# Reordering the Strassen–Winograd gate/up products per FFN unit, with a separate weight path for the first full unit

A Trainium2 kernel in Tile, reviewed for correctness before it was run.

## The reference

~~~python
import numpy as np
import jax, jax.numpy as jnp
from jax import lax
D_MODEL = 2048
BATCH = 1
SEQ = 512
DEPTH = 1
D_MIX = D_MODEL
GLA_HEADS = 4
GLA_DK = 64
GLA_DV = 128
GLA_GATE_RANK = 16
GLA_GATE_NORMALIZER = 16.0
HGRN_HEADS = 4
HGRN_DK = 128
HGRN_DV = 128
MLA_HEADS = 8
MLA_Q_RANK = 512
MLA_KV_RANK = 512
MLA_NOPE = 128
MLA_ROPE = 64
MLA_DV = 128
ROPE_THETA = 10000.0
D_FF = -(-8 * D_MODEL // (3 * 256)) * 256
CHUNK = 64
Q_BLOCK = 128
EPS = 1e-6
IN_SIZES = (
    GLA_HEADS * GLA_DK,
    GLA_HEADS * GLA_DK,
    GLA_HEADS * GLA_DV,
    GLA_GATE_RANK,
    GLA_HEADS * GLA_DV,
    HGRN_HEADS * HGRN_DK,
    HGRN_HEADS * HGRN_DK,
    HGRN_HEADS * HGRN_DV,
    HGRN_HEADS * HGRN_DV,
    MLA_Q_RANK,
    MLA_KV_RANK,
    MLA_ROPE,
)
D_IN = sum(IN_SIZES)
kernel_name = "hybrid_gla_hgrn2_mla_sandwich_trunk"
def rms_norm(x, gain):
    xf = x.astype(jnp.float32)
    y = xf * lax.rsqrt(jnp.mean(xf * xf, axis=-1, keepdims=True) + EPS)
    return (y * gain.astype(jnp.float32)).astype(x.dtype)
def gated_head_norm(o, gate, gain):
    B, S, H, dv = o.shape
    y = rms_norm(o, gain) * jax.nn.silu(gate.reshape(B, S, H, dv))
    return y.reshape(B, S, H * dv)
def heads(t, n):
    B, S, _ = t.shape
    return t.reshape(B, S, n, -1).transpose(0, 2, 1, 3)
def chunk_gated_linear_attention(q, k, v, log_g, scale):
    B, H, T, dk = q.shape
    dv = v.shape[-1]
    n = T // CHUNK
    def to_chunks(t):
        return t.astype(jnp.float32).reshape(B, H, n, CHUNK, t.shape[-1]).transpose(2, 0, 1, 3, 4)
    qc, kc, vc, gc = to_chunks(q) * scale, to_chunks(k), to_chunks(v), to_chunks(log_g)
    causal = jnp.tril(jnp.ones((CHUNK, CHUNK), dtype=bool))
    def step(S, inp):
        qi, ki, vi, gi = inp
        b = jnp.cumsum(gi, axis=-2)
        diff = b[..., :, None, :] - b[..., None, :, :]
        decay = jnp.exp(jnp.where(causal[:, :, None], diff, -jnp.inf))
        A = jnp.einsum('bhid,bhijd,bhjd->bhij', qi, decay, ki)
        o = A @ vi + jnp.einsum('bhid,bhde->bhie', qi * jnp.exp(b), S)
        b_last = b[..., -1:, :]
        S = jnp.exp(b_last[..., 0, :])[..., None] * S + jnp.einsum(
            'bhjd,bhje->bhde', ki * jnp.exp(b_last - b), vi)
        return S, o
    S0 = jnp.zeros((B, H, dk, dv), jnp.float32)
    _, o = lax.scan(step, S0, (qc, kc, vc, gc))
    return o.transpose(1, 2, 0, 3, 4).reshape(B, H, T, dv)
def apply_rope(x, cos, sin):
    xf = x.astype(jnp.float32)
    x1, x2 = jnp.split(xf, 2, axis=-1)
    y = jnp.concatenate([x1 * cos - x2 * sin, x2 * cos + x1 * sin], axis=-1)
    return y.astype(x.dtype)
def causal_mla_attention(q_nope, q_pe, k_nope, k_pe, v):
    B, H, T, dn = q_nope.shape
    dv = v.shape[-1]
    nb = T // Q_BLOCK
    scale = (MLA_NOPE + MLA_ROPE) ** -0.5
    qn = q_nope.reshape(B, H, nb, Q_BLOCK, dn).transpose(2, 0, 1, 3, 4)
    qp = q_pe.reshape(B, H, nb, Q_BLOCK, MLA_ROPE).transpose(2, 0, 1, 3, 4)
    starts = jnp.arange(nb, dtype=jnp.int32) * Q_BLOCK
    key_idx = jnp.arange(T, dtype=jnp.int32)
    def block(args):
        qn_b, qp_b, start = args
        s = (jnp.einsum('bhqd,bhkd->bhqk', qn_b, k_nope)
             + jnp.einsum('bhqr,bkr->bhqk', qp_b, k_pe)).astype(jnp.float32) * scale
        q_idx = start + jnp.arange(Q_BLOCK, dtype=jnp.int32)
        s = jnp.where(key_idx[None, :] <= q_idx[:, None], s, -jnp.inf)
        p = jax.nn.softmax(s, axis=-1).astype(v.dtype)
        return jnp.einsum('bhqk,bhkd->bhqd', p, v)
    o = lax.map(block, (qn, qp, starts))
    return o.transpose(1, 0, 3, 2, 4).reshape(B, T, H, dv)
def hybrid_mixer(h, cos, sin, lb, w_in, gla_gate_w2, gla_gate_b, gla_out_norm, hgrn_out_norm,
                 mla_q_norm, mla_wq_b, mla_kv_norm, mla_wkv_b, mla_out_norm, w_out):
    B, S, _ = h.shape
    proj = h @ w_in
    split_at = [int(c) for c in np.cumsum(IN_SIZES)[:-1]]
    (gq, gk, gv, g_low, g_out, hq, hf, hi, h_out, qc, kvc, kpe) = jnp.split(proj, split_at, axis=-1)
    log_a = jax.nn.log_sigmoid((g_low @ gla_gate_w2 + gla_gate_b).astype(jnp.float32)) / GLA_GATE_NORMALIZER
    o_gla = chunk_gated_linear_attention(heads(gq, GLA_HEADS), heads(gk, GLA_HEADS), heads(gv, GLA_HEADS),
                                         heads(log_a, GLA_HEADS), GLA_DK ** -0.5)
    y_gla = gated_head_norm(o_gla.transpose(0, 2, 1, 3).astype(h.dtype), g_out, gla_out_norm)
    log_f = jnp.logaddexp(jnp.log(lb), jnp.log1p(-lb) + jax.nn.log_sigmoid(hf.astype(jnp.float32)))
    k_h = 1.0 - jnp.exp(log_f)
    o_hg = chunk_gated_linear_attention(heads(jax.nn.silu(hq), HGRN_HEADS), heads(k_h, HGRN_HEADS),
                                        heads(hi, HGRN_HEADS), heads(log_f, HGRN_HEADS), 1.0)
    y_hg = gated_head_norm(o_hg.transpose(0, 2, 1, 3).astype(h.dtype), h_out, hgrn_out_norm)
    q = (rms_norm(qc, mla_q_norm) @ mla_wq_b).reshape(B, S, MLA_HEADS, MLA_NOPE + MLA_ROPE)
    q_nope, q_pe = q[..., :MLA_NOPE], apply_rope(q[..., MLA_NOPE:], cos[:, :, None, :], sin[:, :, None, :])
    kv = (rms_norm(kvc, mla_kv_norm) @ mla_wkv_b).reshape(B, S, MLA_HEADS, MLA_NOPE + MLA_DV)
    k_nope, v = kv[..., :MLA_NOPE], kv[..., MLA_NOPE:]
    k_pe = apply_rope(kpe, cos, sin)
    o_mla = causal_mla_attention(q_nope.transpose(0, 2, 1, 3), q_pe.transpose(0, 2, 1, 3),
                                 k_nope.transpose(0, 2, 1, 3), k_pe, v.transpose(0, 2, 1, 3))
    y_mla = rms_norm(o_mla.reshape(B, S, MLA_HEADS * MLA_DV), mla_out_norm)
    return jnp.concatenate([y_gla, y_hg, y_mla], axis=-1) @ w_out
def setup_inputs(seed: int = 0) -> dict:
    key = jax.random.key(seed)
    ks = jax.random.split(key, 24)
    L = DEPTH
    def w(k, shape, fan_in):
        return jax.random.normal(k, shape, jnp.float32) * fan_in ** -0.5
    def gain(k, shape):
        return 1.0 + 0.02 * jax.random.normal(k, shape, jnp.float32)
    return {
        "x": jax.random.normal(ks[0], (BATCH, SEQ, D_MODEL), jnp.float32),
        "positions": jnp.broadcast_to(jnp.arange(SEQ, dtype=jnp.int32), (BATCH, SEQ)),
        "attn_pre_norm": gain(ks[1], (L, D_MODEL)),
        "w_in": w(ks[2], (L, D_MODEL, D_IN), D_MODEL),
        "gla_gate_w2": w(ks[3], (L, GLA_GATE_RANK, GLA_HEADS * GLA_DK), GLA_GATE_RANK),
        "gla_gate_b": 0.1 * jax.random.normal(ks[4], (L, GLA_HEADS * GLA_DK), jnp.float32),
        "gla_out_norm": gain(ks[5], (L, GLA_DV)),
        "hgrn_lb_logits": 0.5 * jax.random.normal(ks[6], (L, HGRN_HEADS * HGRN_DK), jnp.float32),
        "hgrn_out_norm": gain(ks[7], (L, HGRN_DV)),
        "mla_q_norm": gain(ks[8], (L, MLA_Q_RANK)),
        "mla_wq_b": w(ks[9], (L, MLA_Q_RANK, MLA_HEADS * (MLA_NOPE + MLA_ROPE)), MLA_Q_RANK),
        "mla_kv_norm": gain(ks[10], (L, MLA_KV_RANK)),
        "mla_wkv_b": w(ks[11], (L, MLA_KV_RANK, MLA_HEADS * (MLA_NOPE + MLA_DV)), MLA_KV_RANK),
        "mla_out_norm": gain(ks[12], (L, MLA_HEADS * MLA_DV)),
        "w_out": w(ks[13], (L, D_MIX, D_MODEL), D_MIX),
        "attn_post_norm": gain(ks[14], (L, D_MODEL)),
        "ffn_pre_norm": gain(ks[15], (L, D_MODEL)),
        "w_gate": w(ks[16], (L, D_MODEL, D_FF), D_MODEL),
        "w_up": w(ks[17], (L, D_MODEL, D_FF), D_MODEL),
        "w_down": w(ks[18], (L, D_FF, D_MODEL), D_FF),
        "ffn_post_norm": gain(ks[19], (L, D_MODEL)),
    }
def reference(x, positions, attn_pre_norm, w_in, gla_gate_w2, gla_gate_b, gla_out_norm,
              hgrn_lb_logits, hgrn_out_norm, mla_q_norm, mla_wq_b, mla_kv_norm, mla_wkv_b,
              mla_out_norm, w_out, attn_post_norm, ffn_pre_norm, w_gate, w_up, w_down, ffn_post_norm):
    inv_freq = ROPE_THETA ** (-jnp.arange(0, MLA_ROPE, 2, dtype=jnp.float32) / MLA_ROPE)
    ang = positions.astype(jnp.float32)[..., None] * inv_freq
    cos, sin = jnp.cos(ang), jnp.sin(ang)
    cs = jnp.cumsum(jax.nn.softmax(hgrn_lb_logits.astype(jnp.float32), axis=0), axis=0)
    lower_bounds = cs - cs[0]
    for l in range(DEPTH):
        h = rms_norm(x, attn_pre_norm[l])
        m = hybrid_mixer(h, cos, sin, lower_bounds[l], w_in[l], gla_gate_w2[l], gla_gate_b[l],
                         gla_out_norm[l], hgrn_out_norm[l], mla_q_norm[l], mla_wq_b[l],
                         mla_kv_norm[l], mla_wkv_b[l], mla_out_norm[l], w_out[l])
        x = x + rms_norm(m, attn_post_norm[l])
        u = rms_norm(x, ffn_pre_norm[l])
        f = (jax.nn.silu(u @ w_gate[l]) * (u @ w_up[l])) @ w_down[l]
        x = x + rms_norm(f, ffn_post_norm[l])
    return x
_first_inputs = setup_inputs
def setup_inputs(seed=0):
    import zlib
    import numpy as np
    out = dict(_first_inputs(seed))
    spreads = {}
    factors = {'gla_gate_b': 4.463,
     'gla_out_norm': 8.0,
     'hgrn_out_norm': 8.0,
     'mla_q_norm': 4.387,
     'mla_kv_norm': 2.777,
     'mla_out_norm': 4.098,
     'attn_post_norm': 3.382,
     'ffn_pre_norm': 3.308,
     'ffn_post_norm': 5.052}
    for name, (base, spread) in spreads.items():
        noise = np.random.default_rng([zlib.crc32(name.encode()), seed]).standard_normal(out[name].shape)
        drawn = base * np.exp(spread * noise) if base else spread * noise
        out[name] = __import__('jax').numpy.asarray(drawn.astype(out[name].dtype))
    for name, factor in factors.items():
        out[name] = (out[name] * factor).astype(out[name].dtype)
    return out
_narrow_inputs = setup_inputs
def setup_inputs(seed=0):
    out = dict(_narrow_inputs(seed))
    wider = {'gla_out_norm': 4.1, 'hgrn_out_norm': 4.55, 'mla_out_norm': 3.97, 'ffn_post_norm': 4.0}
    for name, times in wider.items():
        mean = out[name].mean()
        out[name] = (mean + times * (out[name] - mean)).astype(out[name].dtype)
    return out
_drawn_inputs = setup_inputs
def setup_inputs(seed=0):
    import zlib
    import numpy as np
    out = dict(_drawn_inputs(seed))
    spreads = {}
    factors = {}
    for name, (base, spread) in spreads.items():
        noise = np.random.default_rng([zlib.crc32(name.encode()), seed]).standard_normal(out[name].shape)
        drawn = base * np.exp(spread * noise) if base else spread * noise
        out[name] = __import__('jax').numpy.asarray(drawn.astype(out[name].dtype))
    for name, factor in factors.items():
        out[name] = (out[name] * factor).astype(out[name].dtype)
    return out
~~~

## The kernel before

This version passed the check below.

Parts that the change does not touch are left out, as marked.

~~~python
from contextlib import ExitStack
import numpy as np
import concourse.bass as bass
import concourse.tile as tile
from concourse import mybir
F32 = mybir.dt.float32
F32R = mybir.dt.float32r
I32 = mybir.dt.int32
U8 = mybir.dt.uint8
AF = mybir.ActivationFunctionType
ALU = mybir.AluOpType
PSUM = bass.MemoryType.PSUM
P = 128
S = 512
D = 2048
KT = D // P
DFF = 5632
FT = DFF // P
EPS = 1e-6
NTT = S // P
NU = 62
NMIX = 15
NR = 3
NEA = 8
NPRE = 24
NUNIT = FT // 4
GPRE = NPRE // 4
LOGEXP = "natural_log_exp_and_others"
NPOOL = 16
NWARM = 8
NROW = DFF * D // 4 // 2048
LEVELS = (64, 32, 16, 8, 4, 2, 1)
O_GQ, O_GK, O_GV, O_GLOW, O_GOUT = 0, 256, 512, 1024, 1040
O_HQ, O_HF, O_HI, O_HOUT = 1552, 2064, 2576, 3088
O_QC, O_KVC, O_KPE = 3600, 4112, 4624
C_PRE, C_POST, C_FFN = 0, 16, 32
C_MQ, C_MKV, C_MO = 48, 52, 56
C_GO, C_HO, C_LB, C_GB = 64, 65, 66, 70
C_INVF, C_SGN = 72, 73
NCC = 74
TWO_PI = 2.0 * np.pi
# ... lines 42 to 49 left out
class Net:
# ... lines 51 to 60 left out
    def u(self, dt=F32):
        return self.U.tile([P, 512], dt, tag="u", name=self.nm("u"))
    def mx(self, dt=F32):
        return self.M.tile([P, 512], dt, tag="m", name=self.nm("m"))
    def sm(self, n=4, dt=F32):
        return self.C.tile([P, 8], dt, tag="small", name=self.nm("sm"), bufs=20)[:, :n]
    def acc(self):
        return self.PA.tile([P, 512], F32, tag="acc", name=self.nm("acc"))
    def aux(self):
        return self.PX.tile([P, 512], F32, tag="aux", name=self.nm("aux"))
    def hp(self, off=40000):
        return self.tc.high_priority(off)
    def wload(self, src, n=1024):
        st = self.R.tile([P, 1024], F32, tag="ws", name=self.nm("ws"), bufs=NR)[:, :n]
        self.nc.sync.dma_start(st, src)
        return st
    def whi(self, st, n=1024):
        h = self.R.tile([P, 1024], F32R, tag="wh", name=self.nm("wh"), bufs=NR)[:, :n]
# ... lines 79 to 84 left out
    def wlo(self, st, h, n=1024, pool=0):
        nc = self.nc
        lo = self.R.tile([P, 1024], F32R, tag="wl", name=self.nm("wl"), bufs=NR)[:, :n]
# ... lines 88 to 200 left out
    def run(self, ctx):
        tc, nc, t = self.tc, self.nc, self.t
        E = ctx.enter_context
        self.C = E(tc.tile_pool(name="cst", bufs=1))
        self.R = E(tc.tile_pool(name="ring", bufs=1))
        self.U = E(tc.tile_pool(name="uni", bufs=NU))
        self.PA = E(tc.tile_pool(name="pacc", bufs=4, space=PSUM))
        self.PX = E(tc.tile_pool(name="paux", bufs=4, space=PSUM))
        nc.scalar.preload_act_table_set(LOGEXP)
        self.consts()
        with tc.tile_pool(name="mix", bufs=NMIX) as self.M:
            c = lambda shape, dt, name: self.M.tile(shape, dt, name=name, bufs=1)
# ... lines 213 to 219 left out
        with tc.tile_pool(name="ec", bufs=1, reuse_waits="tile") as self.EC:
            self.wout()
    def consts(self):
        nc, t = self.nc, self.t
        c = lambda shape, dt, name: self.C.tile(shape, dt, name=name)
# ... lines 225 to 249 left out
    def wfirst(self, src):
        nc = self.nc
        r = [self.R.tile([P, 1024], dt, tag=tag, name=self.nm(tag), bufs=NR)
# ... lines 253 to 264 left out
    def first_blocks(self, w, evac):
# ... lines 266 to 289 left out
        self.rx = self.C.tile([P, NTT], F32, name="rx")
# ... lines 291 to 393 left out
    def prep_lb(self):
        nc = self.nc
        lg = self.col[:, C_LB:C_LB + 4]
        c = lambda n: self.C.tile([P, 4], F32, name=n)
# ... lines 398 to 454 left out
    def gla_group(self, q, k, b, esc, heads, done):
# ... lines 456 to 458 left out
        A = []
# ... lines 460 to 472 left out
        for li, s in enumerate(LEVELS):
# ... lines 474 to 493 left out
            if pair:
                qt = self.qz[self.nqz % len(self.qz)]
                self.nqz += 1
                for h in range(2):
                    hs = slice(64 * h, 64 * h + 64)
                    c3 = lambda ap: ap[hs].rearrange("p (c n) s -> p c n s", c=NTT)
                    nc.vector.tensor_tensor(
                        qt[hs].rearrange("p (c h n s) -> p c h n s", c=NTT, h=2, s=s)[:, :, h],
                        c3(v3(q)[:, :, 1, :]), c3(dv[:, :, 1, :]), op=ALU.mult)
                ps = self.aux()
                for c in range(NTT):
                    mm(ps[:m, c * P:(c + 1) * P], lhsT=kt[:, c * P:c * P + m],
                       rhs=qt[:, c * P:(c + 1) * P], start=True, stop=True)
                pv = [ps[:m].rearrange("p (c h n s) -> p c h n s", c=NTT, h=2, s=s)[:, :, h]
                      for h in range(2)]
            else:
                qt = self.M.tile([P, 256], F32, tag="qt", name=self.nm("qt"), bufs=4)
# ... lines 511 to 513 left out
                for c in range(NTT):
                    mm(ps[:m, c * 64:(c + 1) * 64], lhsT=kt[:, c * P:c * P + m],
                       rhs=qt[:, c * 64:(c + 1) * 64], start=True, stop=True)
                pv = [ps[:m, :256].rearrange("p (c n s) -> p c n s", c=NTT, s=s)]
            nbc = nb // NTT
# ... lines 519 to 544 left out
        for c in range(3):
            for (v, vh, p0, p1, _) in heads:
                mm(ps[p0:p1, c * P:(c + 1) * P], lhsT=kt[:, c * P + p0:c * P + p1],
                   rhs=v[c][:, vh * P:(vh + 1) * P], start=True, stop=True)
        st = self.mx()
        nc.vector.tensor_copy(st[:, :P], ps[:, :P])
# ... lines 551 to 556 left out
        ss = self.sm(NTT * nh)
        for hi, (v, vh, p0, p1, idx) in enumerate(heads):
            ps = self.aux()
            for c in range(NTT):
                cs = slice(c * P, (c + 1) * P)
                mm(ps[:, cs], lhsT=A[hi][:, cs], rhs=v[c][:, vh * P:(vh + 1) * P],
                   start=True, stop=c == 0)
                if c:
                    mm(ps[:, cs], lhsT=e[p0:p1, cs], rhs=st[p0:p1, (c - 1) * P:c * P],
                       start=False, stop=True)
            o = (q, k)[hi]
            nc.scalar.copy(o, ps)
            sq = self.mx()
            nc.scalar.activation(sq, o, AF.Square)
            nc.vector.reduce_sum(ss[:, hi * NTT:(hi + 1) * NTT],
                                 sq.rearrange("p (c e) -> p c e", c=NTT),
                                 axis=mybir.AxisListType.X)
            res.append((idx, o))
        rs = self.rstd(ss, P, NTT * nh)
        for hi, (idx, o) in enumerate(res):
            done.append((idx, o, rs[:, hi * NTT:(hi + 1) * NTT]))
    def rope_tables(self):
        nc, t = self.nc, self.t
        pi = self.mx(I32)
        nc.scalar.dma_start(pi, t["pos"].broadcast_to([P, S]))
        V = nc.vector
# ... lines 583 to 598 left out
        V.tensor_scalar(self.cosT, r, -2.0, 1.0, op0=ALU.mult, op1=ALU.add)
    def rope(self, x, p1, y):
        nc = self.nc
        xs = self.mx()
        for b in range(0, p1, 64):
            nc.scalar.copy(xs[b:b + 32], x[b + 32:b + 64])
            nc.scalar.copy(xs[b + 32:b + 64], x[b:b + 32])
        nc.gpsimd.tensor_tensor(xs[:p1], xs[:p1], self.sinT[:p1], op=ALU.mult)
        nc.vector.tensor_tensor(y[:p1], x[:p1], self.cosT[:p1], op=ALU.mult)
        nc.vector.tensor_tensor(y[:p1], y[:p1], xs[:p1], op=ALU.add)
    def rope_k(self, low):
        nc = self.nc
# ... lines 611 to 614 left out
    def lat_norm(self, xs, c0):
        nc = self.nc
        sqs = []
        for x in xs:
            sq = self.mx()
            nc.scalar.activation(sq, x, AF.Square)
            sqs.append(sq)
        for i in (0, 2):
            nc.vector.tensor_tensor(sqs[i], sqs[i], sqs[i + 1], op=ALU.add)
# ... lines 624 to 627 left out
    def mla(self, qn, kvn, y):
# ... lines 629 to 634 left out
        def prep(h):
            if h % 4 == 0:
                vs[h // 4] = v = []
                def ev_v(tt, ps):
                    o = self.u()
                    nc.scalar.copy(o, ps)
                    v.append(o)
                self.gemm_tm(t["wkvv"], h // 4, kvn, ev_v)
            if h % 2 == 0:
# ... lines 644 to 675 left out
        def scores(h, tt):
# ... lines 677 to 683 left out
            pn = ps[:, :n]
            mm(pn, lhsT=qh[:, ts], rhs=kh[:, :n], start=True, stop=False)
            mm(pn, lhsT=qh[:, ts], rhs=kl[:, :n], start=False, stop=False)
            mm(pn, lhsT=ql[:, ts], rhs=kh[:, :n], start=False, stop=False)
            mm(pn, lhsT=rr[:, ts], rhs=self.kph[:, :n], start=False, stop=False)
            mm(pn, lhsT=rr[rs, ts], rhs=self.kpl[rs, :n], start=False, stop=True)
            s = self.mx()
            m = self.sm(1)
# ... lines 692 to 739 left out
        NUN = 8 * NTT
        for i in range(NUN + 3):
            if i < NUN:
                su[i] = scores(i // NTT, i % NTT)
            if i % NTT == 1 and i // NTT + 2 < 8:
                stage = prep(i // NTT + 2)
                next(stage)
# ... lines 747 to 754 left out
            if 0 <= j < NUN:
                pu[j] = transp(su.pop(j), (j % NTT + 1) * P)
            j = i - 3
            if j >= 0:
                pv(j // NTT, j % NTT, pu.pop(j))
        self.ssum = ssum
    def wout_chunk(self, y, b, kc, ps, ts=slice(0, S)):
# ... lines 762 to 787 left out
    def wout(self):
# ... lines 789 to 791 left out
        with ExitStack() as ea:
            self.M = ea.enter_context(tc.tile_pool(name="ea", bufs=NEA, reuse_waits="tile"))
            with self.hp():
                for b in range(2):
                    for c in range(2):
                        m, q = self.u(), self.mx()
                        nc.scalar.copy(m, self.wps[b][c])
                        nc.vector.tensor_copy(q, p2[b][c])
                        self.ms.append(m)
                        p2[b][c] = q
            with tc.manual_schedule(engines={mybir.EngineType.PE, mybir.EngineType.DVE,
                                             mybir.EngineType.Activation, mybir.EngineType.Pool}):
                self.bridge(p2, ea)
    def gv(self):
        return self.EC.tile([P, 512], F32, tag="g", name=self.nm("g"), bufs=4)
    def bridge(self, q01, ea):
        tc, nc, t, y = self.tc, self.nc, self.t, self.y
        H = (slice(0, 256), slice(256, 512))
        tt_ = nc.vector.tensor_tensor
        x2d, hd, pcd = t["x2d"], t["hd"], t["pcd"]
        ss = self.C.tile([P, 16], F32, name="ss2")
        mss = self.mx()
        ps, rs, sqs = {}, {}, {}
        pre_, post, cur = {}, {}, [0]
        hq = lambda: self.M.tile([P, 256], F32, tag="hq", name=self.nm("hq"), bufs=12)
        rm = [self.EC.tile([P, 256], F32, name=f"rm{i}") for i in range(2)]
        r2 = [self.EC.tile([P, 256], F32, name=f"r2{i}") for i in range(2)]
        def at(d, i, f, *args):
            d.setdefault(i, []).append((f, args))
        def ocolsum():
            rs["o"] = self.colsum([self.ssum])
# ... lines 823 to 851 left out
        def evac(b, hf):
# ... lines 853 to 855 left out
            for c in range(2):
                tt_(m[c], ps[b, hf, 1][c], self.rbm[:, H[hf]], op=ALU.mult)
            for c in range(2):
                tt_(m[c], m[c], ps[b, hf, 0][c], op=ALU.add)
            sqs[b, hf] = []
            for c in range(2):
                sq = hq()
                nc.scalar.activation(sq, self.ms[2 * b + c][:, H[hf]], AF.Square)
                if b < 7:
                    nc.gpsimd.tensor_tensor(mss[:, H[hf]], mss[:, H[hf]], sq, op=ALU.add)
                sqs[b, hf].append(sq)
        def colsum(hf):
            p = self.aux()
            for i in range(2):
                tt = 2 * hf + i
                ws = [mss[:, tt * P:(tt + 1) * P]]
                ws += [q[:, i * P:(i + 1) * P] for q in sqs[7, hf]]
                for j, wq in enumerate(ws):
                    nc.tensor.matmul(p[:, i:i + 1], lhsT=wq, rhs=self.one,
                                     start=j == 0, stop=j == len(ws) - 1)
            rs[hf] = p[:, :2]
        def rstd(hf):
            rs[hf] = self.rstd(rs[hf], D, 2)
        def bcast(hf):
            p = self.aux()
            for i in range(2):
                nc.tensor.matmul(p[:, i * P:(i + 1) * P],
                                 lhsT=rs[hf][:, i:i + 1].broadcast_to([P, P]),
                                 rhs=self.ident, start=True, stop=True)
            rs[hf] = p[:, :256]
        def rcopy(dst, hf):
# ... lines 887 to 891 left out
        def xk(hf, k):
            m, x = self.ms[k][:, H[hf]], xr.pop(k)
            nc.vector.scalar_tensor_tensor(m, m, self.g(C_POST + k), rm[hf],
                                           op0=ALU.mult, op1=ALU.mult)
# ... lines 896 to 902 left out
        def trout(kq, tt):
            p = trp.pop((kq, tt))
            o, q = self.mx(), self.mx()
            nc.scalar.copy(o, p)
# ... lines 907 to 913 left out
        A = {n: [None] * 8 for n in ("A11", "A12", "A22", "S1", "S2", "S3", "S4")}
        def asplit(n, k, x):
            a = A[n][k] = self.u(F32R)
            nc.scalar.activation(a[:, :256], x, AF.Copy)
            at(pre_, cur[0] + 1, tt_, a[:, 256:], x, a[:, :256], ALU.subtract)
        def uk(hf, k):
            m = self.ms[k][:, H[hf]]
            nc.vector.scalar_tensor_tensor(m, m, self.g(C_FFN + k), r2[hf],
                                           op0=ALU.mult, op1=ALU.mult)
            if hf == 0:
                asplit(("A11", "A12")[k // 8], k % 8, m)
        sv = {}
        def spair(k, part):
            a11, a21 = (self.ms[k][:, h] for h in H)
            a12, a22 = (self.ms[k + 8][:, h] for h in H)
            if part == 0:
                s1, s2, s3 = hq(), hq(), hq()
                tt_(s3, a11, a21, op=ALU.subtract)
                tt_(s1, a21, a22, op=ALU.subtract)
                asplit("S3", k, s3)
                tt_(s2, s1, a11, op=ALU.subtract)
                asplit("S1", k, s1)
                sv[k] = s2
            else:
                s4, s2 = hq(), sv.pop(k)
                tt_(s4, a12, s2, op=ALU.add)
                asplit("S2", k, s2)
                asplit("S4", k, s4)
                asplit("A22", k, a22)
        un = [{} for _ in range(NUNIT)]
        wgu = t["wgu"]
        KIND = {1: "A11", 2: "A12", 3: "S4", 4: "A22", 5: "S1", 6: "S2", 7: "S3"}
        two = range(2)
        def ebt(tag):
            if tag == "ws":
                return self.R.tile([P, 1024], F32, tag="ws", name=self.nm("ws"), bufs=NR)
            return self.EB.tile([P, 1024], F32, tag=tag, name=self.nm(tag),
                                bufs={"wt": 4, "wsx": 3}[tag])
        def wl(u, key, q, j, tag):
            d = un[u]
            if tag == "u":
                d[key, j] = (self.u(), self.u())
                for h, o in enumerate(d[key, j]):
                    nc.sync.dma_start(o, wgu[u, q, j][:, h * 512:(h + 1) * 512])
            else:
                d[key, j] = ebt(tag)
                nc.sync.dma_start(d[key, j], wgu[u, q, j])
        def wacc(u, key, q, j):
            nc.gpsimd.dma_start(un[u][key, j], wgu[u, q, j], accum_op=ALU.add)
        def wadd(u, key, other, j, last=False):
            a, b = un[u][key, j], un[u][other, j]
            if last:
                un[u].pop((other, j))
            if isinstance(b, tuple):
                for h in two:
                    sl = slice(h * 512, (h + 1) * 512)
                    tt_(a[:, sl], a[:, sl], b[h], op=ALU.add)
            else:
                tt_(a, a, b, op=ALU.add)
        def prod(u, n, j, pre=False):
            d = un[u]
            def f(wh, wl):
                if j == 0:
                    if n in (1, 5) or (n == 6 and u < GPRE) or (n == 2 and pre):
                        d["ps", n] = [self.acc(), self.acc()]
                    elif n in (2, 3):
                        d["ps", n] = [self.aux(), self.aux()]
                    else:
                        d["ps", n] = d.pop(("ps", {6: 1, 7: 6, 4: 7}[n]))
                fresh = n in (1, 2, 3, 5) or (n == 6 and u < GPRE)
                for tt in two:
                    ps = d["ps", n][tt]
                    for kk in two:
                        a = A[KIND[n]][2 * j + kk]
                        hi, lo = (a[:, z + tt * P:z + (tt + 1) * P] for z in (0, 256))
                        w = slice(kk * 512, (kk + 1) * 512)
                        mm = lambda x, y, st, sp: nc.tensor.matmul(
                            ps, lhsT=x, rhs=y, start=st, stop=sp, skip_group_check=True)
                        mm(hi, wh[:, w], fresh and j == 0 and kk == 0, False)
                        mm(hi, wl[:, w], False, False)
                        mm(lo, wh[:, w], False, j == 3 and kk == 1)
            return f
        def pre1(u):
            d = un[u]
            ps = d.pop(("ps", 1))
            d["p1"] = [self.gv(), self.gv()]
            for tt in two:
                nc.scalar.copy(d["p1"][tt], ps[tt])
                nc.sync.dma_start(pcd[u, 0, tt], d["p1"][tt])
        def pre2(u):
            d = un[u]
            ps, p1 = d.pop(("ps", 2)), d.pop("p1")
            for tt in two:
                tt_(p1[tt], p1[tt], ps[tt], op=ALU.add)
                nc.sync.dma_start(pcd[u, 1, tt], p1[tt])
        def pload(u):
            d = un[u]
            d["p1"], d["g1"] = [self.u(), self.u()], [self.u(), self.u()]
            for tt in two:
                nc.sync.dma_start(d["p1"][tt], pcd[u, 0, tt])
                nc.sync.dma_start(d["g1"][tt], pcd[u, 1, tt])
        def acopy(u, key, n):
            d = un[u]
            d[key] = [self.gv() if key == "q" else self.u() for _ in two]
            for tt in two:
                nc.scalar.copy(d[key][tt], d["ps", n][tt])
            if n == 5:
                d.pop(("ps", n))
        def comb(u, dst, src, n, op, swap=False, last=True):
            d = un[u]
            o = d[dst] if dst in d else [self.gv() if dst == "q" else self.u() for _ in two]
            for tt in two:
                a, b = d[src][tt], d["ps", n][tt]
                tt_(o[tt], *((b, a) if swap else (a, b)), op=op)
            d[dst] = o
            if last:
                d.pop(("ps", n))
        def silu(u, key):
            for v in un[u][key]:
                nc.scalar.activation(v, v, AF.Silu)
        def silux(u):
            d = un[u]
            ps = d.pop(("ps", 4))
            d["g2"] = [self.u(), self.u()]
            for tt in two:
                nc.scalar.activation(d["g2"][tt], ps[tt], AF.Silu)
        def hmul(u, key, g):
            d = un[u]
            for tt in two:
                tt_(d[key][tt], d[key][tt], d[g][tt], op=ALU.mult)
            d.pop(g)
        def htr(u, key):
            d = un[u]
            src = d.pop(key)
            d["tp"] = [self.aux(), self.aux()]
            for e in two:
# ... lines 1050 to 1054 left out
        def hst(u, half):
            for e, p in enumerate(un[u].pop("tp")):
                o = self.EC.tile([P, 512], F32, tag="ht", name=self.nm("ht"), bufs=2)
                nc.scalar.copy(o, p)
                nc.sync.dma_start(hd[u, half, e], o)
        items = [(lambda b=b, kc=kc: self.wload(t["wo"][b, kc]), wout_mm(b, kc, hf), 256)
                 for hf in range(2) for b in range(2, 8) for kc in range(4)]
        NB = 24
        at(post, 0, ocolsum)
        at(pre_, 2, orstd)
        at(post, 3, obcast)
        at(pre_, 5, ocopy)
        for k in range(4):
            at(pre_, 5 + 2 * k, ofix, k)
        for hf in range(2):
            o = hf * NB
            for b in range(2, 8):
                at(pre_, o + 4 * (b - 2) + 5, evac, b, hf)
            z = o + NB
            at(post, z + 1, colsum, hf)
            at(pre_, z + 3, rstd, hf)
            at(post, z + 4, bcast, hf)
            at(pre_, z + 6, rcopy, rm, hf)
            for k in range(KT):
                at(pre_, z + 4 + k // 2, xload, hf, k)
                at(pre_, z + 6 + k // 2, xk, hf, k)
            for kq in range(4):
                for tt in range(2):
                    at(post, z + 9 + 2 * kq, tr, kq, 2 * hf + tt)
                    at(pre_, z + 10 + 2 * kq, trout, kq, 2 * hf + tt)
            at(pre_, z + 17, rstd2, hf)
            at(post, z + 17 + hf, bcast, hf)
            at(pre_, z + 19 + hf, rcopy, r2, hf)
            if hf == 0:
                for k in range(KT):
                    at(pre_, z + 19 + k // 2, uk, hf, k)
            else:
                for k in range(8):
                    at(pre_, z + 20 + 3 * k, uk, hf, k)
                    at(pre_, z + 20 + 3 * k, uk, hf, k + 8)
                    at(pre_, z + 21 + 3 * k, spair, k, 0)
                    at(pre_, z + 22 + 3 * k, spair, k, 1)
        for u in range(GPRE):
            for n, ev in ((1, pre1), (2, pre2)):
                for j in range(4):
                    items.append((lambda u=u, n=n, j=j: self.wload(wgu[u, n - 1, j]),
                                  prod(u, n, j, True), 256))
                at(pre_, len(items), ev, u)
        npre = len(items)
        tops = {}
        SUB, ADD = ALU.subtract, ALU.add
        quads = range(4)
        def item(u, key, n, j):
            items.append((lambda: un[u].pop((key, j)) if n in (4, 7)
                          else un[u][key, j], prod(u, n, j), 0))
        def early(i, f, *args):
            at(pre_, max(i, npre - 4), f, *args)
        for u in range(GPRE, NUNIT):
            B = len(items)
            for j in quads:
                item(u, "a", 1, j)
                early(B + j - 5, wl, u, "a", 0, j, "wt")
                early(B + j - 4, wl, u, "b", 2, j, "wsx" if j < 3 else "ws")
                at(pre_, B + j, wadd, u, "a", "b", j)
            at(pre_, B + 4, acopy, u, "p1", 1)
            for j in quads:
                item(u, "a", 5, j)
                item(u, "c", 3, j)
                at(pre_, B + 2 * j - 1, wl, u, "c", 3, j, "ws")
                at(pre_, B + 2 * j + 3, wadd, u, "a", "c", j)
                at(pre_, B + 2 * j + 4, wadd, u, "b", "c", j, True)
            at(pre_, B + 11, acopy, u, "q", 5)
            at(pre_, B + 12, comb, u, "c12", "q", 3, ADD)
            for j in quads:
                item(u, "a", 6, j)
                item(u, "e", 2, j)
                at(pre_, B + 2 * j + 7, wl, u, "e", 1, j, "ws")
                at(pre_, B + 2 * j + 12, wadd, u, "a", "e", j, True)
            at(pre_, B + 19, comb, u, "c12", "c12", 6, SUB, False, False)
            for j in quads:
                item(u, "b", 7, j)
            at(pre_, B + 20, comb, u, "p1", "p1", 2, ADD)
            at(pre_, B + 20, silu, u, "p1")
            at(pre_, B + 21, hmul, u, "c12", "p1")
            at(post, B + 22, htr, u, "c12")
            at(pre_, B + 23, hst, u, 0)
            for j in quads:
                item(u, "a", 4, j)
            at(pre_, B + 24, comb, u, "q", "q", 7, SUB, False, False)
            at(pre_, B + 28, silux, u)
            at(pre_, B + 29, hmul, u, "q", "g2")
            at(post, B + 30, htr, u, "q")
            at(pre_, B + 31, hst, u, 1)
            for z in range(7):
                at(pre_, B + 4 * z, lambda: next(self.bg, 0))
        for u in range(GPRE):
            B = len(items)
            at(pre_, B - 2, pload, u)
            for j in quads:
                item(u, "a", 5, j)
                item(u, "c", 3, j)
                tag = ("ws", "ws", "wt", "wt", "wt", "wt")[(4 * u + j) % 6]
                ia = B - 8 + j if j < 2 else B - 5 + j
                at(pre_, ia, wl, u, "a", 0, j, tag)
                at(pre_, ia, wacc, u, "a", 2, j)
                at(pre_, B + j - 5, wl, u, "b", 2, j, "wsx" if j < 3 else "ws")
                at(pre_, B + 2 * j - 5, wl, u, "c", 3, j, "u")
                at(pre_, B + 2 * j - 1, wadd, u, "a", "c", j)
                at(pre_, B + 2 * j, wadd, u, "b", "c", j, True)
            at(pre_, B + 2, silu, u, "g1")
            for z in range(2):
                at(pre_, B + 10 * z, lambda: next(self.bg, 0))
            at(pre_, B + 7, comb, u, "q", "p1", 5, SUB, True)
            at(pre_, B + 8, comb, u, "c12", "q", 3, ADD)
            for j in quads:
                item(u, "a", 6, j)
                at(pre_, B + j + 4, wl, u, "e", 1, j, "u")
                at(pre_, B + j + 9, wadd, u, "a", "e", j, True)
            at(pre_, B + 12, comb, u, "c12", "c12", 6, SUB, False, False)
            at(pre_, B + 13, hmul, u, "c12", "g1")
            at(post, B + 14, htr, u, "c12")
            at(pre_, B + 15, hst, u, 0)
            for j in quads:
                item(u, "b", 7, j)
            at(pre_, B + 16, comb, u, "q", "q", 7, SUB, False, False)
            for j in quads:
                item(u, "a", 4, j)
            at(pre_, B + 20, comb, u, "p1", "p1", 4, ADD)
            at(pre_, B + 20, silu, u, "p1")
            at(pre_, B + 21, hmul, u, "q", "p1")
            at(post, B + 22, htr, u, "q")
            at(pre_, B + 23, hst, u, 1)
        self.down_items(items, pre_, post, tops, at)
        srcs, his, los = [], [], []
        nt = 0
        for i in range(len(items) + 2):
            cur[0] = i
            n = min(i + 3, len(items))
            while len(srcs) < n:
                srcs.append(items[len(srcs)][0]())
            while len(his) < n:
                his.append(self.whi(srcs[len(his)]))
            for f, args in sorted(pre_.get(i, ()), key=lambda v: v[0] is not rcopy):
                f(*args)
            if i + 5 == npre:
                nt = npre
                ea.close()
                self.EB = ea.enter_context(tc.tile_pool(name="eb", bufs=1, reuse_waits="tile"))
            while nt and nt <= i + 3:
                for f, args in tops.get(nt, ()):
                    f(*args)
                nt += 1
            while len(los) < n:
                j = len(los)
                los.append(self.wlo(srcs[j], his[j], 1024, items[j][2] if j > NPOOL else 0))
            if i < len(items):
                items[i][1](his[i], los[i])
                his[i] = los[i] = srcs[i] = None
            for f, args in post.get(i, ()):
                f(*args)
        assert next(self.bg, 1) == 1
    def down_items(self, items, pre_, post, tops, at):
        nc, t = self.nc, self.t
        base = len(items)
        duos = [NPRE + 4 * d for d in range((FT - NPRE) // 4)] + [4 * d for d in range(NPRE // 4)]
        chunks = [duos[:1]] + [duos[i:i + 2] for i in range(1, len(duos), 2)]
        nchunk = len(chunks)
        S, raw, W = {}, {}, {}
        acc = {}
        bank = {}
        gr, x2, ssc = {}, {}, {}
        D, G = nc.vector, nc.gpsimd
        def sload(d):
            r = raw[d] = {}
# ... lines 1229 to 1231 left out
        def ssum13(d):
# ... lines 1233 to 1235 left out
            D.tensor_tensor(r["21"], r["11"], r["21"], op=ALU.subtract)
            r["S3"] = r.pop("21")
        def ssum2(d):
            r = raw[d]
            D.tensor_tensor(r["11"], r["S1"], r["11"], op=ALU.subtract)
            r["S2"] = r.pop("11")
        def ssum4(d):
            r = raw[d]
            D.tensor_tensor(r["S2"], r["12"], r["S2"], op=ALU.add)
            r["S4"] = r.pop("S2")
        KEY = {"A11": "11", "A12": "12", "A22": "22", "S1": "S1", "S2": "S2", "S3": "S3",
               "S4": "S4"}
        def conv(d, kind):
            S[d, kind] = self.split(raw[d][KEY[kind]])
        ORDER = (1, 5, 6, 3, 7, 2, 4)
        LAST = (1, 5, 6, 2, 3, 7, 4)
        KIND = {1: "A11", 2: "A12", 3: "S4", 4: "A22", 5: "S1", 6: "S2", 7: "S3"}
        SRC = {1: 0, 2: 2, 3: 3, 4: 7, 5: 4, 6: 5, 7: 6}
        TAGS = ("wt", "ws", "wsx", "wt", "ws", "wsx", "wt", "ws", "wsx", "wt")
        def load(i, p, n, d):
            tag = TAGS[i % 10]
            if tag == "ws":
                st = self.R.tile([P, 1024], F32, tag="ws", name=self.nm("ws"), bufs=NR)
            else:
                st = self.EB.tile([P, 1024], F32, tag=tag, name=self.nm(tag),
                                  bufs={"wt": 4, "wsx": 3}[tag])
            W[i] = st
            q = SRC[n]
            nc.sync.dma_start(st, (t["wd"][q] if q < 4 else t["td"][q - 4])[p, duos.index(d)])
        def which(p, n):
            return p if n == 2 else "ab"[p ^ (n in (5, 3))]
        def prod(c, p, n, d):
            def f(wh, wl):
                if (c, p, n) == (0, 0, 1) and d == chunks[0][0]:
                    bank["a"] = [self.acc(), self.acc()]
                    bank["b"] = [self.acc(), self.acc()]
                if c == 0 and n == 2 and d == chunks[0][0]:
                    bank[p] = [self.aux(), self.aux()]
                ps = bank[which(p, n)]
                hi, lo = S[d, KIND[n]]
                first = d == chunks[c][0] and (n in (1, 5) or (n == 2 and c == 0))
                last = d == chunks[c][-1]
                for tt in range(2):
                    for j in range(2):
                        a = slice(j * 256 + tt * P, j * 256 + (tt + 1) * P)
                        w = slice(j * 512, (j + 1) * 512)
                        mm = lambda l, r, st, sp: nc.tensor.matmul(
                            ps[tt], lhsT=l[:, a], rhs=r[:, w], start=st, stop=sp,
                            skip_group_check=True)
                        mm(hi, wh, first and j == 0, False)
                        mm(hi, wl, False, False)
                        mm(lo, wh, False, last and j == 1)
            return f
        EV = {1: ("C11", 1), 5: ("C22", 1), 6: ("C12", -1), 3: ("C12", 1), 7: ("C22", -1),
# ... lines 1290 to 1318 left out
        def stat(p, name, tt):
            f = acc[p, name, tt]
            row, cc = int(name[1]) - 1, 2 * int(name[2]) - 2 + p
            if row not in ssc:
                ssc[row] = self.C.tile([P, 2, 4], F32, name=f"ssc{row}")
# ... lines 1324 to 1347 left out
        D_ = 2048
# ... lines 1349 to 1358 left out
        for c, ds in enumerate(chunks):
            for p in range(2):
                b0 = len(items)
                for o, n in enumerate(ORDER if (c, p) != (nchunk - 1, 1) else LAST):
                    for k, d in enumerate(ds):
                        i = len(items)
                        j = i - base
                        at(pre_, max(base - 4, i - 7), load, j, p, n, d)
                        items.append((lambda j=j: W.pop(j), prod(c, p, n, d), 0))
                    if n in EV:
                        at(pre_, len(items), evac, c, p, n)
                if c + 1 < nchunk:
                    nx = chunks[c + 1]
                    m = len(ds)
                    for k, d in enumerate(nx):
# ... lines 1374 to 1379 left out
                        else:
                            at(pre_, b0 + k, ssum2, d)
                            at(pre_, b0 + 2 * m + 2 + k, ssum4, d)
                            for o, n in enumerate(ORDER):
                                if n not in (1, 5):
                                    at(pre_, b0 + m * o + 1 + k, conv, d, KIND[n])
        end = len(items)
        at(pre_, end - 13, tail_grow)
        at(pre_, end - 9, tail_loads)
# ... lines 1389 to 1402 left out
def _fm(w, cols=None):
    if cols is not None:
        w = w[:, cols]
    k, n = w.shape
# ... lines 1407 to 1417 left out
def _layout(i):
    f = {k: np.asarray(v) for k, v in i.items()}
    a = {}
    a["xT"] = np.ascontiguousarray(
        f["x"][0].T).reshape(KT, P, S)
    w = f["w_in"][0]
    a["wf"] = _fm(w, np.concatenate([
        _r(O_HF, 512), _r(O_HQ, 512), _r(O_GK, 256), _r(O_GQ, 256),
        _r(O_QC, 512), _r(O_KVC, 512)]))
    a["wt"] = _tm(w, np.concatenate([_r(O_HI, 512), _r(O_GV, 512), _r(O_GOUT, 512),
                                     _r(O_HOUT, 512)]))
    a["w80"] = np.ascontiguousarray(
# ... lines 1430 to 1440 left out
    a["wo"] = _fm(f["w_out"][0])
    a["wgu"] = np.ascontiguousarray(np.stack([f["w_gate"][0], f["w_up"][0]])
                                    .reshape(2, 2, 4, 2, P, NUNIT, 512).transpose(5, 0, 1, 2, 4, 3, 6)
                                    ).reshape(NUNIT, 4, 4, P, 1024)
    order = [NPRE + 4 * d for d in range((FT - NPRE) // 4)] + [4 * d for d in range(NPRE // 4)]
    a["wd"] = np.ascontiguousarray(
        f["w_down"][0].reshape(FT // 4, 2, 2, P, 2, 2, 512)[[k // 4 for k in order]]
        .transpose(2, 4, 5, 0, 3, 1, 6)).reshape(4, 2, FT // 4, P, 1024)
    a["w2"] = np.ascontiguousarray(f["gla_gate_w2"][0])
    a["pos"] = np.ascontiguousarray(f["positions"].reshape(1, S))
    a["grow"] = np.ascontiguousarray(f["ffn_post_norm"].reshape(1, D))
    T = lambda n: f[n][0].reshape(-1, P).T
    invf = np.float32(10000.0) ** (-np.arange(0, 64, 2, dtype=np.float32) / np.float32(64.0))
    sgn = np.where(np.arange(P) % 64 < 32, -1.0, 1.0).astype(np.float32)
    a["cols"] = np.ascontiguousarray(np.concatenate([
        T("attn_pre_norm"), T("attn_post_norm"), T("ffn_pre_norm"), T("mla_q_norm"),
        T("mla_kv_norm"), T("mla_out_norm"), T("gla_out_norm"), T("hgrn_out_norm"),
        T("hgrn_lb_logits"), T("gla_gate_b"), np.tile(invf, 4)[:, None], sgn[:, None]], axis=1))
# ... lines 1459 to 1467 left out
def kernel(**inputs):
    import concourse.bacc as bacc
    from concourse.bass_utils import run_bass_kernel_spmd
    arrays = _layout(inputs)
    nc = bacc.Bacc("TRN2", target_bir_lowering=False, num_devices=1)
    t = {n: nc.dram_tensor(n + "_in", v.shape, mybir.dt.from_np(v.dtype),
                           kind="ExternalInput").ap() for n, v in arrays.items()}
    for n, shape in (("x2d", (4, 4, P, 512)), ("hd", (NUNIT, 2, 2, P, 512)),
                     ("pcd", (GPRE, 2, 2, P, 512)),
                     ("td", (4, 2, FT // 4, P, 1024))):
        t[n] = nc.dram_tensor(n, shape, F32, kind="Internal").ap()
    out = nc.dram_tensor("out_y", (S, D), F32, kind="ExternalOutput").ap()
    with tile.TileContext(nc, schedule_with_timeline_sim=True) as tc, ExitStack() as ctx:
        Net(tc, t, out).run(ctx)
    r = run_bass_kernel_spmd(nc, [{n + "_in": v for n, v in arrays.items()}], core_ids=[0])
    return r.results[0]["out_y"].reshape(1, S, D)
~~~

## The change

The change reorders the seven products of each gate/up unit, so that the products that need longer chains of weight sums come later and the raw-weight products (`e` or `c`) fill the gaps between them. The evacuation steps `comb`, `silu`, `hmul`, `htr` and `hst` move to match. The first full unit (`lead`) streams its first weight block through the ordinary `wload` ring under key `r`, and forms the sum with `b` in a fresh `wt` tile instead of loading `a` early. A `fetch` helper drops the late raw weights at their last read.

~~~diff
--- before.py
+++ after.py
@@ -960,9 +960,14 @@
                 nc.sync.dma_start(d[key, j], wgu[u, q, j])
         def wacc(u, key, q, j):
             nc.gpsimd.dma_start(un[u][key, j], wgu[u, q, j], accum_op=ALU.add)
         def wadd(u, key, other, j, last=False):
-            a, b = un[u][key, j], un[u][other, j]
+            d = un[u]
+            if (key, j) not in d:
+                d["a", j] = ebt("wt")
+                tt_(d["a", j], d.pop(("r", j)), d[other, j], op=ALU.add)
+                return
+            a, b = d[key, j], d[other, j]
             if last:
                 un[u].pop((other, j))
             if isinstance(b, tuple):
                 for h in two:
@@ -1103,45 +1108,51 @@
         npre = len(items)
         tops = {}
         SUB, ADD = ALU.subtract, ALU.add
         quads = range(4)
+        def fetch(u, key, n, j):
+            d = un[u]
+            if key == "r":
+                d["r", j] = self.wload(wgu[u, 0, j])
+                return d["r", j]
+            if n in (4, 7) or (n == 2 and j > 1) or (n == 3 and u < GPRE and j > 1):
+                return d.pop((key, j))
+            return d[key, j]
         def item(u, key, n, j):
-            items.append((lambda: un[u].pop((key, j)) if n in (4, 7)
-                          else un[u][key, j], prod(u, n, j), 0))
+            items.append((lambda: fetch(u, key, n, j), prod(u, n, j), 0))
         def early(i, f, *args):
             at(pre_, max(i, npre - 4), f, *args)
+        def seq(u, order):
+            for key, n, j in order:
+                item(u, key, n, j)
+        run4 = lambda key, n: [(key, n, j) for j in quads]
         for u in range(GPRE, NUNIT):
             B = len(items)
+            lead = u == GPRE
+            seq(u, run4("r" if lead else "a", 1)
+                + [v for j in quads for v in (("a", 5, j), ("c", 3, j))]
+                + [("a", 6, 0), ("e", 2, 0), ("a", 6, 1), ("e", 2, 1), ("a", 6, 2), ("a", 6, 3),
+                   ("e", 2, 2)] + run4("b", 7) + [("e", 2, 3)] + run4("a", 4))
             for j in quads:
-                item(u, "a", 1, j)
-                early(B + j - 5, wl, u, "a", 0, j, "wt")
+                if not lead:
+                    at(pre_, B + j - 5, wl, u, "a", 0, j, "wt")
                 early(B + j - 4, wl, u, "b", 2, j, "wsx" if j < 3 else "ws")
                 at(pre_, B + j, wadd, u, "a", "b", j)
-            at(pre_, B + 4, acopy, u, "p1", 1)
-            for j in quads:
-                item(u, "a", 5, j)
-                item(u, "c", 3, j)
                 at(pre_, B + 2 * j - 1, wl, u, "c", 3, j, "ws")
                 at(pre_, B + 2 * j + 3, wadd, u, "a", "c", j)
                 at(pre_, B + 2 * j + 4, wadd, u, "b", "c", j, True)
+                at(pre_, B + (7, 9, 12, 14)[j], wl, u, "e", 1, j, "ws")
+                at(pre_, B + (12, 14, 15, 18)[j], wadd, u, "a", "e", j, j < 2)
+            at(pre_, B + 4, acopy, u, "p1", 1)
             at(pre_, B + 11, acopy, u, "q", 5)
             at(pre_, B + 12, comb, u, "c12", "q", 3, ADD)
-            for j in quads:
-                item(u, "a", 6, j)
-                item(u, "e", 2, j)
-                at(pre_, B + 2 * j + 7, wl, u, "e", 1, j, "ws")
-                at(pre_, B + 2 * j + 12, wadd, u, "a", "e", j, True)
-            at(pre_, B + 19, comb, u, "c12", "c12", 6, SUB, False, False)
-            for j in quads:
-                item(u, "b", 7, j)
-            at(pre_, B + 20, comb, u, "p1", "p1", 2, ADD)
-            at(pre_, B + 20, silu, u, "p1")
-            at(pre_, B + 21, hmul, u, "c12", "p1")
-            at(post, B + 22, htr, u, "c12")
-            at(pre_, B + 23, hst, u, 0)
-            for j in quads:
-                item(u, "a", 4, j)
-            at(pre_, B + 24, comb, u, "q", "q", 7, SUB, False, False)
+            at(pre_, B + 18, comb, u, "c12", "c12", 6, SUB, False, False)
+            at(pre_, B + 23, comb, u, "q", "q", 7, SUB, False, False)
+            at(pre_, B + 24, comb, u, "p1", "p1", 2, ADD)
+            at(pre_, B + 25, silu, u, "p1")
+            at(pre_, B + 26, hmul, u, "c12", "p1")
+            at(post, B + 27, htr, u, "c12")
+            at(pre_, B + 28, hst, u, 0)
             at(pre_, B + 28, silux, u)
             at(pre_, B + 29, hmul, u, "q", "g2")
             at(post, B + 30, htr, u, "q")
             at(pre_, B + 31, hst, u, 1)
@@ -1149,42 +1160,36 @@
                 at(pre_, B + 4 * z, lambda: next(self.bg, 0))
         for u in range(GPRE):
             B = len(items)
             at(pre_, B - 2, pload, u)
+            seq(u, [("a", 5, 0), ("a", 5, 1), ("c", 3, 0), ("c", 3, 1), ("a", 5, 2), ("a", 5, 3)]
+                + run4("a", 6) + [("c", 3, 2)] + run4("b", 7) + [("c", 3, 3)] + run4("a", 4))
             for j in quads:
-                item(u, "a", 5, j)
-                item(u, "c", 3, j)
                 tag = ("ws", "ws", "wt", "wt", "wt", "wt")[(4 * u + j) % 6]
                 ia = B - 8 + j if j < 2 else B - 5 + j
                 at(pre_, ia, wl, u, "a", 0, j, tag)
                 at(pre_, ia, wacc, u, "a", 2, j)
                 at(pre_, B + j - 5, wl, u, "b", 2, j, "wsx" if j < 3 else "ws")
-                at(pre_, B + 2 * j - 5, wl, u, "c", 3, j, "u")
-                at(pre_, B + 2 * j - 1, wadd, u, "a", "c", j)
-                at(pre_, B + 2 * j, wadd, u, "b", "c", j, True)
+                at(pre_, B + (-5, -4, -2, 0)[j], wl, u, "c", 3, j, "u")
+                at(pre_, B + (0, 1, 4, 5)[j], wadd, u, "a", "c", j)
+                at(pre_, B + (0, 1, 5, 7)[j], wadd, u, "b", "c", j, j < 2)
+                at(pre_, B + j + 3, wl, u, "e", 1, j, "u")
+                at(pre_, B + j + 8, wadd, u, "a", "e", j, True)
             at(pre_, B + 2, silu, u, "g1")
             for z in range(2):
                 at(pre_, B + 10 * z, lambda: next(self.bg, 0))
-            at(pre_, B + 7, comb, u, "q", "p1", 5, SUB, True)
-            at(pre_, B + 8, comb, u, "c12", "q", 3, ADD)
-            for j in quads:
-                item(u, "a", 6, j)
-                at(pre_, B + j + 4, wl, u, "e", 1, j, "u")
-                at(pre_, B + j + 9, wadd, u, "a", "e", j, True)
-            at(pre_, B + 12, comb, u, "c12", "c12", 6, SUB, False, False)
-            at(pre_, B + 13, hmul, u, "c12", "g1")
-            at(post, B + 14, htr, u, "c12")
-            at(pre_, B + 15, hst, u, 0)
-            for j in quads:
-                item(u, "b", 7, j)
-            at(pre_, B + 16, comb, u, "q", "q", 7, SUB, False, False)
-            for j in quads:
-                item(u, "a", 4, j)
+            at(pre_, B + 6, comb, u, "q", "p1", 5, SUB, True)
+            at(pre_, B + 10, comb, u, "c12", "q", 6, SUB, False, False)
+            at(pre_, B + 15, comb, u, "q", "q", 7, SUB, False, False)
+            at(pre_, B + 16, comb, u, "c12", "c12", 3, ADD)
+            at(pre_, B + 17, hmul, u, "c12", "g1")
+            at(post, B + 18, htr, u, "c12")
+            at(pre_, B + 19, hst, u, 0)
             at(pre_, B + 20, comb, u, "p1", "p1", 4, ADD)
-            at(pre_, B + 20, silu, u, "p1")
-            at(pre_, B + 21, hmul, u, "q", "p1")
-            at(post, B + 22, htr, u, "q")
-            at(pre_, B + 23, hst, u, 1)
+            at(pre_, B + 21, silu, u, "p1")
+            at(pre_, B + 22, hmul, u, "q", "p1")
+            at(post, B + 23, htr, u, "q")
+            at(pre_, B + 24, hst, u, 1)
         self.down_items(items, pre_, post, tops, at)
         srcs, his, los = [], [], []
         nt = 0
         for i in range(len(items) + 2):
~~~

## The check

The check is the build for the chip, then a run in the instruction-level simulator with its race detector on. The run must end, and the outputs must be finite and agree with the reference within bounds. The ways it can end:

A. it passes
B. a data race: two accesses to the same memory (SBUF, PSUM or DRAM) that nothing orders, a PSUM bank conflict among them
C. a semaphore race: a wait that different increments can meet, or an increment or clear that is not ordered with a wait and can change what the wait sees
D. deadlock or hang: instructions wait on each other for ever, whether the build finds the cycle, the simulator stops, or the run times out
E. NaN or inf turns up in an output or on the way
F. wrong values: finite, but they differ from the reference by more than the check allows
G. a read of memory that was never written or still holds another tile's data, or an access out of bounds
H. the build refuses the kernel: no space, an operand or instruction that the hardware rules do not allow, or a check of the builder such as low-precision accumulation
I. the chip stops the program with an error

## The review, before the run

**Timing rule.** At trip i the loop fetches item i+2 and emits its `whi`. It then runs `pre_[i]`, emits `wlo` of item i+2, and issues the product of item i. An in-place `wadd` on the source of item k is therefore safe at `pre_` k-1 or later, or at k-3 or earlier.

**Full units, values.**
- The offsets are n=1 at 0–3, `a5`/`c3` at 4–11, `a6` at 12, 14, 16, 17, `e2` at 13, 15, 18, 23, `b7` at 19–22 and `a4` at 24–27.
- `a6` is split at B+10, 12, 14, 15, and `a += e` runs at B+12, 14, 15, 18. This is safe.
- `e2` and `e3` are popped by `fetch` at B+16 and B+21, after their `wadd`. This is safe.
- `comb` with 6 at B+18 precedes product 7 at B+19. `comb` with 7 at B+23 precedes product 4 at B+24. Product 2 ends at B+23 and is read at B+24. These are safe.

**Partial units, values.**
- `a5` is split at B-2, -1, 2, 3, and `a += c` runs at B+0, 1, 4, 5.
- `a6` is split at B+4..7, and `a += e` runs at B+8..11.
- `b += c` ends at B+7, before the first `b7` split at B+9.
- `c12 = P5-P1-P6+P3` is the same sum in a new order.
- All of these are safe.

**PSUM.** `acc` holds two tiles for the 1/6/7/4 chain and two for product 5. `aux` holds 3, then 2, then the transposes, never more than four banks. Products run in a fixed PE order, and interleaved groups sit in different tiles, which are padded to whole banks.

**Other slots.** `g` never has more than two tiles live, of its four slots. `wt` is freed at B+22+j and refilled at B+23+j. `u` has room in the partial units because A11 and A12 are finished by then. After the lead, `ws` carries `b3` plus two rolling tiles, and the release that each new tile needs stands ahead of that tile's own readers.

**Least trusted: the `ws` ring around the lead unit.** `ws` has `bufs=NR`, which is 3. Here u=6 and B=npre=48+48=96. The tiles in code order are:
- `r0`: `wload` at trip 94, last read by `wadd` at pre 96.
- `r1`: trip 95, last read at pre 97.
- `c0`: pre 95 (`B + 2 * j - 1`), last read by `b += c` at pre 100.
- `b3`: pre 95 (`"wsx" if j < 3 else "ws"`), last read by the split of `b7,3` at trip 116.
- `r2`: trip 96, last read at pre 98.
- `c1` and `r3`: trip 97.

The first three slots go to `r0`, `r1` and `c0`. `wadd` at pre 96 frees `r0`, and `b3` takes that slot because it is first written before `r2`. `r2` then needs `r1`, `c0` or `b3` to be released.

The earliest release is the `r1` sum at pre 97, a vector `tt_`. The `wlo` of `r2` is emitted at trip 96 with `pool` 0, so it should lie wholly on VectorE, though its body is not shown. `manual_schedule` lists DVE, so that `wlo` stands ahead of the sum on the same engine.

The cycle is: the load of `r2` waits for the sum of `r1`, that sum waits behind `wlo(r2)`, and `wlo(r2)` waits for the load of `r2`. Trip 96 needs four live tiles (`r1`, `r2`, `c0`, `b3`) from three slots.

The old code kept `a` in `wt`, so at this point `ws` held only `b3`, `c0` and `c1`. The diff adds the `r` tiles without moving `b3` or `c0`. The scheduler should run out of ready work over slots while the kernel is built.

**Numerics.** The splits and sums are unchanged apart from the order of adds.

Chances: A 9%, B 1%, C 1%, D 83%, E 1%, F 2%, G 1%, H 2%, I 0%.

Forecast: D.

## The result

The version deadlocked.

~~~text
DeadlockException: Deadlock detected!
Tile wsx1831_9565 (needed by I-9566, InstDMACopy from kernel.py::960) is waiting for a slot of tag 'wsx' of pool 'eb' (bufs=3); all of that tag's slots are held by wsx1737_9017, wsx1743_9043, wsx1747_9064.
Tile ws1754_9102 (needed by I-9103, InstDMACopy from kernel.py::75) is waiting for a slot of tag 'ws' of pool 'ring' (bufs=3); all of that tag's slots are held by ws1749_9080, ws1751_9084, ws1752_9086.
If the tiles on a line above must be live at the same time, raise bufs= for their tag or give some of them another tag.
  line 1485, in kernel: with tile.TileContext(nc, schedule_with_timeline_sim=True) as tc, ExitStack() as ctx:
~~~

## The repair

A later version passed the same check. Against the failing version:

~~~diff
--- before.py
+++ after.py
@@ -1106,44 +1106,46 @@
                                   prod(u, n, j, True), 256))
                 at(pre_, len(items), ev, u)
         npre = len(items)
         tops = {}
         SUB, ADD = ALU.subtract, ALU.add
         quads = range(4)
         def fetch(u, key, n, j):
             d = un[u]
             if key == "r":
-                d["r", j] = self.wload(wgu[u, 0, j])
+                with self.hp():
+                    d["r", j] = self.wload(wgu[u, 0, j])
                 return d["r", j]
             if n in (4, 7) or (n == 2 and j > 1) or (n == 3 and u < GPRE and j > 1):
                 return d.pop((key, j))
             return d[key, j]
         def item(u, key, n, j):
             items.append((lambda: fetch(u, key, n, j), prod(u, n, j), 0))
         def early(i, f, *args):
             at(pre_, max(i, npre - 4), f, *args)
         def seq(u, order):
             for key, n, j in order:
                 item(u, key, n, j)
         run4 = lambda key, n: [(key, n, j) for j in quads]
         for u in range(GPRE, NUNIT):
             B = len(items)
             lead = u == GPRE
-            seq(u, run4("r" if lead else "a", 1)
+            seq(u, [("r" if lead and j < 2 else "a", 1, j) for j in quads]
                 + [v for j in quads for v in (("a", 5, j), ("c", 3, j))]
                 + [("a", 6, 0), ("e", 2, 0), ("a", 6, 1), ("e", 2, 1), ("a", 6, 2), ("a", 6, 3),
                    ("e", 2, 2)] + run4("b", 7) + [("e", 2, 3)] + run4("a", 4))
             for j in quads:
-                if not lead:
-                    at(pre_, B + j - 5, wl, u, "a", 0, j, "wt")
-                early(B + j - 4, wl, u, "b", 2, j, "wsx" if j < 3 else "ws")
+                if not lead or j > 1:
+                    early(B + j - (6 if lead else 5), wl, u, "a", 0, j, "wt")
+                early(B + j - (2 if lead and j == 3 else 4), wl, u, "b", 2, j,
+                      "wsx" if j < 3 else "ws")
                 at(pre_, B + j, wadd, u, "a", "b", j)
-                at(pre_, B + 2 * j - 1, wl, u, "c", 3, j, "ws")
+                at(pre_, B + 2 * j - (0 if lead and j == 0 else 1), wl, u, "c", 3, j, "ws")
                 at(pre_, B + 2 * j + 3, wadd, u, "a", "c", j)
                 at(pre_, B + 2 * j + 4, wadd, u, "b", "c", j, True)
                 at(pre_, B + (7, 9, 12, 14)[j], wl, u, "e", 1, j, "ws")
                 at(pre_, B + (12, 14, 15, 18)[j], wadd, u, "a", "e", j, j < 2)
             at(pre_, B + 4, acopy, u, "p1", 1)
             at(pre_, B + 11, acopy, u, "q", 5)
             at(pre_, B + 12, comb, u, "c12", "q", 3, ADD)
             at(pre_, B + 18, comb, u, "c12", "c12", 6, SUB, False, False)
             at(pre_, B + 23, comb, u, "q", "q", 7, SUB, False, False)
~~~

## Which parts matter

Each of these was run through the same check:

- only the part of the repair at lines 1115 to 1115 (from `d["r", j] = self.wload(wgu[u, 0, j])`) of the failing version: deadlocked, as before
- only the part of the repair at lines 1136 to 1140 (from `if not lead:`) of the failing version: passed the check

## Why

The first full unit (u = 6, B = npre = 96) asks the three-slot `ws` ring for four tiles at once. The main loop fetches item i+2 at trip i, so `d["r", j] = self.wload(wgu[u, 0, j])` runs at trips 94 to 97.

At trip 95, `pre_` also loads `c0` (`B + 2 * j - 1`) and `b3` (`"wsx" if j < 3 else "ws"`) into `ws`.

Counting the names handed out by `nm` from `wsx1737`, taken as `b0` at trip 92, gives:
- `b1` = wsx1743 and `b2` = wsx1747;
- `r0` = ws1745 and `r1` = ws1749;
- `c0` = ws1751 and `b3` = ws1752;
- `r2` = ws1754, at trip 96.

Every one of these names that the message prints agrees with it; `r0` is not printed there.

In code order the holders `r1`, `c0` and `b3` come first, and the waiter `r2` comes after them. `r0` is not among the holders: its sum at trip 96 freed its slot, and `b3` took it.

None of the three holders can be released before `r2` arrives:
- `r1` is last read at trip 97, by `tt_(d["a", j], d.pop(("r", j)), d[other, j], op=ALU.add)`.
- `c0` is last read at trip 100.
- `b3` is last read at the split of `b7,3`, trip 116.

`tc.manual_schedule` lists DVE, and the `wlo` of `r2` stands at trip 96, ahead of the sum of `r1`. So the load of `r2` waits for the slot of `r1`, the sum that frees it waits behind that `wlo`, and the `wlo` waits for the load. The body of `wlo` is left out. That it runs on VectorE with `pool` 0 is inferred.

The `wsx` line of the message is a consequence. Counting names on to trip 120 makes wsx1831 the `b0` of the next unit. It comes after its holders `b0`, `b1` and `b2`, whose last readers lie behind the blocked `wlo`.

The runs place the cure in the lines from `if not lead:`, which pass alone. They make three edits for the lead unit:
- `a2` and `a3` are loaded into `wt` at trips 92 and 93;
- `b3` moves to trip 97;
- `c0` moves to trip 96.

In that run all four `r` tiles are still fetched. For j > 1, however, `(key, j)` is now in `d`, so the sum works on the `wt` copy. `r2` and `r3` can then go free after their own `wlo`. `r0`, `r1` and `r2` fill the ring, `c0` takes the slot of `r0`, and `r3` takes that of `r2`. `c1` follows the sum of `r1`, and `b3` follows the `wlo` of `r3`. Each of these loads waits only on work that stands ahead of its own readers.

This is a cure. The demand for slots falls, and no check or buffer count is loosened.

The three edits were not run apart. With the four `r` items kept, counting suggests both kinds are needed (not run):
- With only the `wt` loads, `r2` still meets `r1`, `c0` and `b3`.
- With only the moves, `b3` waits for `r3`, `c0` and `c1`, while the sum that frees `r3` reads `b3`.

The `with self.hp():` around the `wload` is neither enough nor needed: alone it deadlocked as before, and the passing part lacks it. The change of `seq` to `r` for j < 2 is not needed to pass, since the passing part lacks it. It removes the second load of blocks 2 and 3.

## On a chip

The build stops, so no program reaches the chip. The cycle lies in the kernel's own order and three slots, not in a strict checker: emitted with those waits it would hang, since the Trainium skill ("Debugging Trainium Hangs") lists an unsatisfiable set of waits as a cause of hangs. Nothing shown ran on a chip.

## The review in hindsight

The review was right, both in the letter and in the cycle. The step that decided it was listing the `ws` tiles in code order with the trip of each last read. It ended in "Trip 96 needs four live tiles (`r1`, `r2`, `c0`, `b3`) from three slots."

It gave the slot of `r0` to `b3`, left `r2` as the waiter, and named the sum of `r1` behind `wlo(r2)`. The holders ws1749, ws1751 and ws1752 and the waiter ws1754 match this when the names are counted.

It marked as unseen the one inference it needed, that `wlo` with `pool` 0 lies on VectorE. It did not follow the stall on to the next unit's `b0` in `wsx`, which the message also prints, but that is only a consequence.

## What to carry to other kernels

When a change moves a stream of loads into a ring that other loads already use, list every tile of that tag in code order at the seam, with the trip of its last read, and count against `bufs`. A new late reader, such as a sum that takes the streamed tile one trip after the next tile's split, lengthens each tile's life. On engines kept in code order, a load must not need a slot whose release stands behind a reader of that load on the same engine. Raising priority did not help here; fewer tiles live at once did.
